# A change to a kernel

A Trainium2 kernel in Tile. Each change is traced through the code before it is run; then its result is given, and at the end why.

## The inputs

From the reference program:

~~~python
D_MODEL = 1024
BATCH = 1
SEQ = 512
DEPTH = 2
N_A = DEPTH // 2
N_B = DEPTH - N_A
HEAD_DIM = 64
MIX_WIDTH = D_MODEL
MEM_HEADS = 4
MEM_WIDTH = MEM_HEADS * HEAD_DIM
MEM_LEN = 256
CONV_CH = MIX_WIDTH - MEM_WIDTH
CONV_K = 3
NSA_HEADS = CONV_CH // HEAD_DIM
NSA_KV_GROUPS = 2
NSA_HPG = NSA_HEADS // NSA_KV_GROUPS
N_BRANCH = 3
NSA_Q_WIDTH = NSA_HEADS * HEAD_DIM
NSA_GATE_WIDTH = NSA_HEADS * N_BRANCH
CMP_LEN = 32
CMP_STRIDE = 16
CMP_HIDDEN = 256
SEL_BLOCK = 64
SEL_TOPK = 16
N_LOCAL_SEL = 2
WINDOW = 512
Q_BLOCK = 128
REL_BUCKETS = 32
REL_MAX_DIST = 1024
FF_DIM = 4 * D_MODEL
EPS = 1e-6
NEG = -1e30
FORCE_SCORE = 1e4
N_MIXERS = 2
N_MLA_LAYERS = (DEPTH + 1) // 2
N_DIFF_LAYERS = DEPTH // 2
MLA_NOPE = 128
MLA_ROPE = 64
MLA_V = 128
MLA_HEADS = D_MODEL // MLA_V
MLA_Q_LORA = 384
MLA_KV_LORA = 256
MLA_ROPE_THETA = 10000.0
DIFF_HEAD_DIM = 64
DIFF_HEADS = D_MODEL // (2 * DIFF_HEAD_DIM)
DIFF_ROT_DIM = DIFF_HEAD_DIM // 4
ROPE_THETA = 500000.0
D_FF = 4 * D_MODEL
def setup_inputs(seed=0):
    out = dict(first_inputs(seed))
    for name, value in second_inputs(seed + 1).items():
        if name != "x":
            out[name + "_2"] = value
    return out
def setup_inputs(seed=0):
    import zlib
    import numpy as np
    out = dict(_drawn_inputs(seed))
    spreads = {}
    factors = {'b_q_gain': 7.32,
     'kv_norm': 2.912,
     'k_gain': 7.903,
     'cmp_pos': 3.498,
     'mem_norm': 7.072,
     'mem_q_gain': 8.0,
     'mem_k_gain': 8.0,
     'mla_q_norm_2': 8.0,
     'mla_kv_norm_2': 8.0,
     'diff_lambda_q1_2': 3.583,
     'diff_lambda_q2_2': 8.0,
     'diff_lambda_k2_2': 8.0,
     'diff_subln_2': 21.617}
    for name, (base, spread) in spreads.items():
        noise = np.random.default_rng([zlib.crc32(name.encode()), seed]).standard_normal(out[name].shape)
        drawn = base * np.exp(spread * noise) if base else spread * noise
        out[name] = __import__('jax').numpy.asarray(drawn.astype(out[name].dtype))
    for name, factor in factors.items():
        out[name] = (out[name] * factor).astype(out[name].dtype)
    return out
~~~

## The kernel

This version passes the check below. Parts that the changes do not touch are left out, as marked.

~~~python
import math
from contextlib import ExitStack
import numpy as np
import concourse.bass as bass
import concourse.tile as tile
from concourse import mybir
from concourse._compat import with_exitstack
FT = mybir.dt.float32
FR = mybir.dt.float32r
I32 = mybir.dt.int32
AF = mybir.ActivationFunctionType
OP = mybir.AluOpType
# ... lines 13 to 15 left out
P = 128
S = 512
D = 1024
# ... lines 19 to 24 left out
MT = 4
@with_exitstack
def model_kernel(ctx: ExitStack, tc: tile.TileContext, I, out, tap=lambda *a: None, stop=0):
    nc = tc.nc
    cst = ctx.enter_context(tc.tile_pool(name="cst", bufs=1))
    strm = ctx.enter_context(tc.tile_pool(name="strm", bufs=3))
    prs = ctx.enter_context(tc.tile_pool(name="prs", bufs=6))
    big = ctx.enter_context(tc.tile_pool(name="big", bufs=6))
    wrk = ctx.enter_context(tc.tile_pool(name="wrk", bufs=5))
    sml = ctx.enter_context(tc.tile_pool(name="sml", bufs=22))
    psp = ctx.enter_context(tc.tile_pool(name="psp", bufs=3, space=PSUM))
# ... lines 36 to 39 left out
        return wrk.tile([P, 1024], FT, name=name, tag="w4")
    def small(w, name="st"):
        t = sml.tile([P, 12], FT, name=name, tag="st")
# ... lines 43 to 49 left out
        return psp.tile([P, 512], FT, name=name, tag=tag, bufs=2)
# ... lines 51 to 56 left out
    def bankT(name="pt"):
        return turn("T", name)
    def bankF(name="pf"):
        return bank("F", name)
    def bankB(name="po"):
        return bank("O", name)
    def bankST(name="pp"):
        return bankS(name + "s"), bankT(name + "t")
# ... lines 65 to 71 left out
    def split(h, l, src, scale=None):
        if scale is None:
# ... lines 74 to 80 left out
    nc.gpsimd.affine_select(ident, ident, pattern=[[1, P]], base=0, channel_multiplier=-1,
# ... lines 82 to 85 left out
    nc.gpsimd.memset(ndiv, -1.0 / D)
    x = cst.tile([P, MT, D], FT, name="x")
    def r16(name, dtype=FR):
        return big.tile([P, 4096], dtype, name=name, tag="r16")
    def new_xT(name="xT"):
        return tuple(r16(name + c).rearrange("p (k n) -> p k n", k=8) for c in "hl")
    def bcast_row(src, off, n, name="gb"):
        t = wrk.tile([P, 1024], FT, name=name, tag="gb", bufs=2)
# ... lines 94 to 102 left out
    def wraw(segs):
        raw = strm.tile([P, 1024], FT, name="raw", tag="raw")
        for c0, shape, src in segs:
            n = int(np.prod(shape))
            v = raw[:, c0:c0 + n]
# ... lines 108 to 111 left out
    def wload(segs, ncols, gain=None):
        raw = wraw(segs)
# ... lines 114 to 116 left out
        for a, g in enumerate(gains):
# ... lines 118 to 120 left out
    def wcols(src, ld, k, c0, n, base=0):
        return wload([(0, (n,), dram(src, base + k * P * ld + c0, [[ld, P], [1, n]]))], n)
    def wblk(src, ld, k0, nk, c0, n, base=0):
        h, l = wload([(0, (nk, n), dram(src, base + k0 * P * ld + c0, [[ld, P], [P * ld, nk], [1, n]]))], nk * n)
        return (h[:, :nk * n].rearrange("p (k n) -> p k n", k=nk),
                l[:, :nk * n].rearrange("p (k n) -> p k n", k=nk))
    def wblk_segs(src, ld, k0, nk, c0, n, base=0):
        return [(0, (nk, n), dram(src, base + k0 * P * ld + c0, [[ld, P], [P * ld, nk], [1, n]]))]
    def dense_a(nK, lhs, weights, chunks, evac, tail=4, ntok=MT, late=None, ahead=3, hook=None):
        nch = len(chunks)
        dst = {}
        def alloc(t):
            if t in dst:
                return
            if nch == 2:
                if t == 0:
                    rot["S"] = rot["T"] = 0
                dst[t] = list(bankST("acc")) if t < 3 else [bankB("acc"), bankB("acc")]
# ... lines 139 to 141 left out
        def step(k, t, cs=range(nch)):
# ... lines 143 to 145 left out
            for a, b, st, sp in ((lh, wh, k == 0, False), (lh, wl, False, False), (ll, wh, False, k == nK - 1)):
                for c in cs:
                    c0, c1 = chunks[c]
                    mm(dst[t][c][:, :c1 - c0], a, b[:, c0:c1], st, sp)
        head = max(0, nK - tail)
        k0 = 0
        if late is not None:
            k0 = min(ahead, nK)
            for k in range(k0):
                W[k] = weights(k)
            for t in range(ntok):
                if t == 2:
                    late()
                for k in range(k0):
                    step(k, t)
        for k in range(k0, head):
            W[k] = weights(k)
            for t in range(ntok):
                step(k, t)
        k0 = max(k0, head)
        for k in range(k0, nK):
            W[k] = weights(k)
        if hook:
            hook()
        for t in range(ntok):
            if nch == 2 and t == ntok - 1:
                for c in range(2):
                    for k in range(k0, nK):
                        step(k, t, (c,))
            else:
# ... lines 176 to 182 stand in the diff
                for k in range(nK):
                    w, xx = its[k // 4][p // 2], (xh, xl, xh)[p]
                    for m in range(2):
                        i = mm(ps[m][:, a:b], w[:, k % 4, m * P:(m + 1) * P], xx[:, k, a:b],
                               p == 0 and k == 0, p == 2 and k == nK - 1)
                        if p == 0 and k == 0:
                            firsts.append(i)
            return firsts
        def part(ps, its, a, b, after):
            firsts = []
            for m in range(2):
                for k in range(nK):
                    wh, wl = its[k // 4]
                    ch = wh[:, k % 4, m * P:(m + 1) * P]
                    cl = wl[:, k % 4, m * P:(m + 1) * P]
                    i = mm(ps[m][:, a:b], ch, xh[:, k, a:b], k == 0 and a == 0, False)
                    if k == 0:
                        if after:
                            order(i, after[m])
                        firsts.append(i)
                    mm(ps[m][:, a:b], ch, xl[:, k, a:b], False, False)
                    mm(ps[m][:, a:b], cl, xh[:, k, a:b], False, k == nK - 1)
            return firsts
        W = dict(pre or {})
        def load(u):
            if u < nU and u not in W:
                W[u] = [weights(u, k0) for k0 in range(0, nK, 4)]
        st = []
# ... lines 211 to 224 stand in the diff
                load(2)
            yield ps
        for u in range(2, nU):
            load(u)
            ps = bankST("pu")
            part(ps, W[u], 0, 512, None)
            if early:
                load(u + 1)
# ... lines 233 to 239 stand in the diff
            ks_ = slice(4 * a, 4 * a + 4)
            split(xT[0][:, ks_, ts_], xT[1][:, ks_, ts_], ps.rearrange("p (k n) -> p k n", k=4))
    def rms_rstd(src, n=D, eps=1e-6):
        sq = w4("sq")
        ss = small(1, "ss")
        nc.scalar.activation(sq[:, :n], src, AF.Square, accum_out=ss)
        return rstd_of(ss, 1, n, eps)
    def rms_norm(src, gb):
        r = rms_rstd(src)
        xn = w4("xn")
        if gb is None:
            nc.vector.tensor_scalar(xn, src, r, None, op0=OP.mult)
        else:
            nc.vector.scalar_tensor_tensor(xn, src, r, gb, op0=OP.mult, op1=OP.mult)
        return xn
    def next_xT(norm):
        box = {}
        def after(t, ps):
            if t == 0:
                box["xT"] = new_xT()
            if t > 0:
                to_xT(box["xT"], t - 1, box["src"])
            src = box["src"] = norm(t, ps)
            if t == MT - 1:
                box["late"] = lambda: to_xT(box["xT"], t, src, True)
        return after, box
# ... lines 266 to 268 left out
    def layer_norm(t, ps, gb, bb, alpha=ALPHA, dst=None):
        xt = x[:, t, :]
        st = small(4, "ln")
# ... lines 272 to 277 left out
        nc.scalar.activation(sq, xt, AF.Square, bias=nmu, accum_out=st[:, 3:4])
        xg = w4("xg")
        nc.vector.scalar_tensor_tensor(xg, xt, nmu, gb, op0=OP.add, op1=OP.mult)
        r = rstd_of(st[:, 3:4], 1, D, 1e-5)
        for c in (slice(0, 512), slice(512, D)) if dst is not None else (slice(0, D),):
            nc.vector.scalar_tensor_tensor(xt[:, c], xg[:, c], r, bb[:, c], op0=OP.mult, op1=OP.add)
            if dst is not None:
                nc.sync.dma_start(dst[:, c], xt[:, c])
    def head_norm(dst, src, nh, eps=1e-6, np_=P):
        sq = w4("hsq")[:np_]
        nc.scalar.activation(sq[:, :nh * 64], src, AF.Square)
        ss = small(nh, "hss")[:np_]
        nc.vector.reduce_sum(ss, sq[:, :nh * 64].rearrange("p (h d) -> p h d", d=64), axis=AX.X)
        r = rstd_of(ss, nh, 64, eps)
        nc.vector.tensor_tensor(dst.rearrange("p (h d) -> p h d", d=64),
                                src.rearrange("p (h d) -> p h d", d=64),
                                r[:, :, None].to_broadcast([np_, nh, 64]), op=OP.mult)
# ... lines 295 to 306 left out
    def params():
# ... lines 308 to 310 left out
        for keys, src, cnt, dup in ((("mkg0", "mkg1"), "mem_k_gain", 2, 2), (("mqg0", "mqg1"), "mem_q_gain", 2, 2),
# ... lines 312 to 315 left out
            off = D if src == "mix_norm" else 0
# ... lines 317 to 319 left out
            for a, key in enumerate(keys):
                r0[key] = n + a
            n += cnt
        gps = bankB("gps")
# ... lines 324 to 341 left out
    def pipeline(units, lags, extras=None, fills=None, started=0, post=None):
        extras, fills = extras or {}, fills or {}
        end = len(units) + max(lags)
        assert max(list(extras) + list(fills) + [0]) < end
        for s in range(min(list(extras) + [0]), end):
            for e in extras.get(s, ()):
                e()
            for i, lag in enumerate(lags):
                if (started if i == 0 else 0) <= s - lag < len(units):
                    units[s - lag][i]()
# ... lines 352 to 383 left out
    def probs_T(half, z):
        h, l = pair("pt")
# ... lines 386 to 388 left out
        for a in range(half + 1):
            T = bankT("pT")
            skip = P if a == half else 0
            for c in range(2):
                kt = 2 * a + (1 - c if skip else c)
                for b in range(2):
                    c0 = c * 256 + b * P
                    if c0 >= skip:
                        nc.tensor.transpose(T[:, c0:c0 + P], z[:, b, kt * P:(kt + 1) * P], ident)
# ... lines 398 to 403 left out
    def av(o, vs, pt, nkt, first=True, last=True):
        for kt in range(nkt):
            vh, vl = vs(kt)
            ph, pl = pt(kt)
            mm(o, vh, ph, first and kt == 0, False)
            mm(o, vh, pl, False, False)
            mm(o, vl, ph, False, last and kt == nkt - 1)
    def av_stack(o, vs, pt, nkt, first=True, last=True):
        for kt in range(nkt):
            ph, pl = pt(kt)
            mm(o, vs(kt), ph, first and kt == 0, False)
# ... lines 415 to 420 left out
    def mem_norms():
        gb = bcast_row(I["mem_norm"], 0, D)
# ... lines 423 to 426 left out
    def mem_kv(L, mT):
# ... lines 428 to 430 left out
        its = {}
        def weights(k):
            if k % 2 == 0:
                its[k // 2] = wblk(I["mem_w_kv"], 512, k, 2, 0, 512, base=L * D * 512)
# ... lines 435 to 437 left out
        def evac(t, ps):
            head_norm(kn[:, t, :256], ps[0][:, :256], 4)
            split(v[:, t, :, 0, :], v[:, t, :, 1, :], ps[0][:, 256:].rearrange("p (h d) -> p h d", h=4))
        dense_a(8, lambda k, t: (mT[0][:, k, t * P:(t + 1) * P], mT[1][:, k, t * P:(t + 1) * P]),
                weights, [(0, 512)], evac, ntok=2)
        def finish():
            T = bankB("mkT").rearrange("p (a n) -> p a n", a=2)
# ... lines 445 to 448 left out
            stack(kv[:, :, 0, :], kv[:, :, 1, :], T, f"mkg{L}")
            return ks, v
        return finish
    def mem_attention(L, qm, ks, v, oT):
        qs = []
        for a in range(2):
            T = bankB("mqT"), bankB("mqT")
            dup_T(T, dup_heads(qm[:, :, a * P:(a + 1) * P]))
            h, l = pair("mq")
            h, l = (v.rearrange("p (b n) -> p b n", b=2) for v in (h, l))
            for b in range(2):
                split(h[:, b, :], l[:, b, :], T[b], gcol(f"mqg{L}"))
            qs.append((h, l))
        units = []
        for i in range(0, MT, 2):
            for a in range(2):
                st = {}
                def first(i=i, a=a, st=st):
                    qh, ql = qs[a]
                    mx, sm, rc = small(4, "mmx"), small(4, "msm"), small(4, "mrc")
                    z = w4("mz").rearrange("p (a n) -> p a n", a=4)
                    for b in range(2):
                        sp = bankS("ms").rearrange("p (i n) -> p i n", i=2)
                        prev = None
                        for d in range(2):
                            qc = slice((i + d) * P, (i + d + 1) * P)
                            m1 = mm(sp[:, d, :], qh[:, b, qc], ks[:, 2 * a + b, :], d == 0, False)
                            if prev is not None:
                                order(m1, prev)
                            prev = mm(sp[:, d, :], ql[:, b, qc], ks[:, 2 * a + b, :], False, d == 1)
                        nc.vector.tensor_reduce(mx[:, 2 * b:2 * b + 2], sp, axis=AX.X, op=OP.max, negate=True)
                        for d in range(2):
                            c = 2 * b + d
                            nc.scalar.activation(z[:, c, :], sp[:, d, :], AF.Exp, bias=mx[:, c:c + 1],
                                                 accum_out=sm[:, c:c + 1])
                    nc.vector.reciprocal(rc, sm)
# ... lines 485 to 492 stand in the diff
                        for kt in range(2):
                            for d in range(2):
# ... lines 495 to 507 stand in the diff
    def wrounds(src, ld, c0, n, key=None):
        its = {}
        nk = 1024 // n
        def weights(k):
            b = k // nk
            if b not in its:
                m = min(nk, 8 - b * nk)
                its[b] = wload([(0, (m, n), dram(src, b * nk * P * ld + c0, [[ld, P], [P * ld, m], [1, n]]))], m * n,
                               [gcol(key, b * nk + a) for a in range(m)] if key else None)
            h, l = its[b]
            a = (k % nk) * n
            return h[:, a:a + n], l[:, a:a + n]
        return weights
    def mem_q(xT, weights, hook=None):
        qm = w4("qm").rearrange("p (t n) -> p t n", t=MT)
        dense_a(8, xT_lhs(xT), weights, [(0, 256)], tail=8,
                evac=lambda t, ps: head_norm(qm[:, t, :], ps[0], 4), hook=hook)
        return qm
    C2 = [(0, 512), (512, 1024)]
    def w_out(src, base, oT, after, ks=range(8)):
        lhs = xT_lhs(oT)
        dense_a(len(ks), lambda k, t: lhs(ks[k], t), lambda k: wcols(src, D, ks[k], 0, D, base=base), C2, after)
    def w_out_part(src, base, oT, ks, alpha=None):
        lhs = xT_lhs(oT)
        todo = []
        W = {}
        def load(c, k):
            if c < 2 and (c, k) not in W:
                h, l = wblk(src, D, k, 2, c * 512, 512, base=base)
                for a in range(2):
                    W[c, k + a] = h[:, a, :], l[:, a, :]
        for c in range(2):
            for t in range(MT):
                def unit(c=c, t=t):
# ... lines 542 to 546 left out
                    ps = bankF("wo")
                    for k in ks:
                        (xh, xl), (wh, wl) = lhs(k, t), W[c, k]
                        mm(ps, xh, wh, k == ks[0], False)
                        mm(ps, xh, wl, False, False)
                        mm(ps, xl, wh, False, k == ks[-1])
                    xc = x[:, t, c * 512:(c + 1) * 512]
                    if alpha is None:
# ... lines 555 to 557 left out
                todo.append(unit)
        return todo
    def seven(buf, k0, src, base, first, alpha):
        a11, a12, a21, a22 = (buf[:, 4 * k:4 * k + 4, 256 * t:256 * t + 256] for t, k in ((0, 0), (0, 1), (1, 0), (1, 1)))
        slots = [r16("rw", FT).rearrange("p (s k n) -> p s k n", s=4, k=2) for _ in range(2)]
# ... lines 563 to 565 left out
        st = {}
        def load(b, kh, nh):
            for i in range(2):
                nc.sync.dma_start(b[i], dram(src, base + (k0 + 4 * kh + 2 * i) * P * D + nh * 512,
                                             [[D, P], [P * D, 2], [1, 512]]))
# ... lines 571 to 578 left out
        def product(key, b, a, op, fresh, rows, cols):
# ... lines 580 to 585 left out
            def products():
                if fresh:
                    bank[key] = [(bankF if key == "A" else bankB)("s" + key) for _ in range(2)]
                ps = bank[key]
                ah, al = o["a"]
                for k in range(4):
                    bh, bl = (v[:, k % 2, :] for v in o["b"][k // 2])
                    for n, (p, q) in enumerate(((ah, bh), (ah, bl), (al, bh))):
                        for t in range(2):
                            mm(ps[t], p[:, k, t * P:(t + 1) * P], q, fresh and k == 0 and n == 0, k == 3 and n == 2)
            def evacuation():
                for t in range(2):
                    xc = x[:, 2 * rows + t, cols * 512:cols * 512 + 512]
                    if first and alpha is not None and (rows, cols) not in seen:
# ... lines 600 to 606 left out
        def op5():
            minus(b11, b12, b11)
            st["s"] = quarter()
            nc.vector.tensor_add(st["s"], a21, a22)
            load(b21, 1, 0)
        def op6():
            minus(b11, b22, b11)
            nc.vector.tensor_sub(st["s"], st["s"], a11)
        def op3():
            nc.vector.tensor_sub(st["s"], a12, st["s"])
        def op7():
            minus(b12, b22, b12)
            st["s3"] = quarter()
            nc.vector.tensor_sub(st["s3"], a11, a21)
        def loads():
            load(b11, 0, 0)
            load(b12, 0, 1)
        return loads, [product("A", b11, a11, lambda: load(b22, 1, 1), True, 0, 0),
                       product("B", b11, "s", op5, True, 1, 1),
                       product("A", b11, "s", op6, False, 0, 1),
                       product("B", b22, "s", op3, False, 0, 1),
                       product("A", b12, "s3", op7, False, 1, 1),
                       product("B", b21, a12, None, True, 0, 0),
                       product("A", b21, a22, lambda: minus(b21, b21, b11), False, 1, 0)]
    def mlp(L, box, w_up, w_down, after, hook=None, tail=3, alpha=None):
# ... lines 632 to 638 stand in the diff
        r2 = None
        for u in range(16):
            if u % 4 == 0:
                if u:
                    loads, todo = seven(r2, 2 * u - 8, w_down, wd, u == 4, alpha)
                    loads()
                r2 = r16("r2", FT).rearrange("p (k n) -> p k n", k=8)
            ps = next(ups)
            rr = w4("rr").rearrange("p (a n) -> p a n", a=2)
            for m in range(2):
                nc.scalar.activation(rr[:, m, :], ps[m], AF.Relu)
                nc.vector.scalar_tensor_tensor(r2[:, (2 * u) % 8 + m, :], ps[m], 0.0, rr[:, m, :],
                                               op0=OP.max, op1=OP.mult)
            for _ in range(2 if u % 4 < 3 else 1):
                if todo:
                    operands, products, evacuation = todo.pop(0)
                    operands()
                    for e in last:
                        e()
                    products()
                    last[:] = [evacuation]
        for e in last:
            e()
        rot["on"] = True
        rs = {}
# ... lines 664 to 675 left out
        dense_a(8, lhs, lambda k: wcols(w_down, D, 24 + k, 0, D, base=wd), C2, after, tail=tail, hook=hook)
# ... lines 677 to 725 left out
    def a_segs(u, k0):
        return wblk_segs(I["a_w_in"], 2560, k0, 4, (768, 1536, 0)[u % 3] + u // 3 * 256, 256)
    def halves(t):
        return t[0].rearrange("p (k n) -> p k n", k=4), t[1].rearrange("p (k n) -> p k n", k=4)
    for t in range(2):
        nc.sync.dma_start(x[:, t, :], I["x"][0, t * P:(t + 1) * P, :])
        if t == 0:
            gb = bcast_row(I["mix_norm"], 0, D)
    raws = [wraw(a_segs(0, k0)) for k0 in (0, 4)]
    for t in range(2, MT):
        nc.sync.dma_start(x[:, t, :], I["x"][0, t * P:(t + 1) * P, :])
    raws.append(wraw(a_segs(1, 0)))
# ... lines 738 to 746 left out
    xT = new_xT()
    xl, rs0 = [], []
    def norm_in(t, n):
        r = rs0[t]
        xn = w4("xn")
        for c in range(n):
            cs = slice(c * (D // n), (c + 1) * (D // n))
            nc.vector.scalar_tensor_tensor(xn[:, cs], x[:, t, cs], r, gb[:, cs], op0=OP.mult, op1=OP.mult)
        xl.append(xn)
    def cut_in(t, pss, low):
        ts_ = slice(t * P, (t + 1) * P)
        for a, ps in enumerate(pss):
            ks_ = slice(4 * a, 4 * a + 4)
            src = ps.rearrange("p (k n) -> p k n", k=4)
            if low:
                nc.vector.tensor_sub(xT[1][:, ks_, ts_], src, xT[0][:, ks_, ts_].bitcast(FT))
            else:
                last = nc.scalar.activation(xT[0][:, ks_, ts_], src, AF.Copy)
        return None if low else last
    def turn_in(t):
        pss = bankST("xt")
        for a, ps in enumerate(pss):
            for k in range(4):
                c0 = (4 * a + k) * P
                i = nc.tensor.transpose(ps[:, k * P:(k + 1) * P], xl[t][:, c0:c0 + P], ident)
        return pss, i
    rs0.append(rms_rstd(x[:, 0, :]))
    norm_in(0, 2)
    rs0.append(rms_rstd(x[:, 1, :]))
    gps = bankB("gr"), bankB("gr"), bankF("gr")
    cols = (0, 512), (512, 1024), (1024, 1248)
    for ps, (c0, c1) in zip(gps, cols):
        mm(ps[0:NH, :c1 - c0], tab, oh[0:33, c0:c1], True, True)
    t0, i0 = turn_in(0)
    i1 = cut_in(0, t0, False)
    order(nc.scalar.activation(prw[0][0], raws[0], AF.Copy), i1)
    norm_in(1, 2)
    t1, i1 = turn_in(1)
    cut_in(0, t0, True)
    i2 = cut_in(1, t1, False)
    cut_in(1, t1, True)
    order(nc.scalar.activation(prw[1][0], raws[1], AF.Copy), i2)
    for n in range(2):
        i3 = nc.vector.tensor_sub(prw[n][1], raws[n], prw[n][0].bitcast(FT))
    for ps, (c0, c1) in zip(gps, cols):
        order(nc.scalar.activation(gs[:, c0:c1], ps[0:NH, :c1 - c0], AF.Copy), i2)
    nc.scalar.activation(prw[2][0], raws[2], AF.Copy)
    for t in range(2, MT):
        rs0.append(rms_rstd(x[:, t, :]))
    nc.vector.tensor_sub(prw[2][1], raws[2], prw[2][0].bitcast(FT))
    norm_in(2, 1)
    split(*prw[3], wraw(a_segs(1, 4)))
    norm_in(3, 1)
    def tables():
        pc = bankB("cb")
        for m in range(31):
            o = 640 + 16 * (30 - m)
            nc.tensor.transpose(pc[:, m * NH:(m + 1) * NH], gs[:, o:o + P], ident[0:NH, 0:NH])
        nc.vector.tensor_copy(cbias[:, :, 0:31].rearrange("p h m -> p m h"),
                              pc[:, :31 * NH].rearrange("p (m h) -> p m h", h=NH))
    pre = {u: [halves(prw[2 * u + a]) for a in range(2)] for u in range(2)}
# ... lines 808 to 814 stand in the diff
            m0["m"] = mem_norms()
        if n == 1:
            mT = r16("mT").rearrange("p (s k n) -> p s k n", s=2, k=8)
            m0["T"] = mT[:, 0], mT[:, 1]
            for t in range(2):
                to_xT(m0["T"], t, m0["m"][t])
            m0["q"] = mem_q(xT, wrounds(I["a_w_in"], 2560, 2304, 256))
        if n == 2:
# ... lines 823 to 836 stand in the diff
        pc = next(zu)
        if j == 0:
            params()
        cs = w4("cs").rearrange("p (a n) -> p a n", a=2)
        for m in range(2):
            nc.scalar.activation(cs[:, m, :], pc[m], AF.Copy)
        side(3 * j)
        pu = next(zu)
        for m in range(2):
            nc.vector.tensor_tensor(cs[:, m, :], pu[m], cs[:, m, :], op=OP.mult)
        yv = w4("yv").rearrange("p (a n) -> p a n", a=2)
        for m in range(2):
            k = 2 * j + m
            nc.vector.tensor_scalar(yv[:, m, :], cs[:, m, :], gcol("conv", 12 + k), None, op0=OP.mult)
            nc.vector.scalar_tensor_tensor(yv[:, m, 1:], cs[:, m, :S - 1], gcol("conv", 6 + k), yv[:, m, 1:],
                                           op0=OP.mult, op1=OP.add)
            nc.vector.scalar_tensor_tensor(yv[:, m, 2:], cs[:, m, :S - 2], gcol("conv", k), yv[:, m, 2:],
                                           op0=OP.mult, op1=OP.add)
        side(3 * j + 1)
        pb = next(zu)
        for m in range(2):
            nc.vector.tensor_tensor(yv[:, m, :], pb[m], yv[:, m, :], op=OP.mult)
        split(oT[0][:, 2 * j:2 * j + 2, :], oT[1][:, 2 * j:2 * j + 2, :], yv)
        side(3 * j + 2)
    nc.sync.dma_start(gd, gs[:, :640])
    tap("oT0h", oT[0].bitcast(FT))
    tap("oT0l", oT[1].bitcast(FT))
    gb = bcast_row(I["mlp_norm"], 0, D)
# ... lines 865 to 869 left out
    after, box = next_xT(res_norm(gb))
    w_out(I["w_out"], 0, oT, after)
    tap("x0", x)
    after, box2 = next_xT(res_norm(None))
# ... lines 874 to 877 left out
            raw = strm.tile([P, 1024], FT, name="raw", tag="raw").rearrange("p (k n) -> p k n", k=4)
            nc.sync.dma_start(raw, dram(I["cmp_w1"], k * P * 256, [[256, P], [P * 256, 4], [1, 256]]))
            split(cw[0][:, k:k + 4, :], cw[1][:, k:k + 4, :], raw)
    mlp(0, box, I["w_up"], I["w_down"], after, load_cw)
# ... lines 882 to 884 left out
    xT = box2["xT"]
# ... lines 886 to 892 left out
    def evac_kv(c0, b):
        def evac(t, ps):
            if c0:
                nc.scalar.activation(kvt[:, t, 0:256], ps[0][:, :256], AF.Copy)
            head_norm(kvt[:, t, 256 + b * P:256 + (b + 1) * P], ps[0][:, c0:c0 + P], 2)
            split(vv[:, t, b, :, 0, :], vv[:, t, b, :, 1, :],
                  ps[0][:, c0 + P:c0 + 2 * P].rearrange("p (g d) -> p g d", g=2))
        return evac
    def evac_q2(t, ps):
        head_norm(qt[:, t, 512:768], ps[0][:, 0:256], 4)
# ... lines 903 to 905 left out
    def stack_keys(b):
        T = bankB("kT"), bankB("kT")
# ... lines 908 to 910 left out
    def compress(b):
# ... lines 912 to 917 left out
        uT = bankB("uT"), bankB("uT")
# ... lines 919 to 931 left out
        hp = bankB("hid")[:, :256]
        for k in range(16):
            if b == 0:
                w1h, w1l = (c[:, k, :] for c in cw)
            else:
                if k % 4 == 0:
                    w1 = wblk(I["cmp_w1"], 256, k, 4, 0, 256, base=2048 * 256)
# ... lines 939 to 952 left out
        T = bankB("hT")
        for a in range(2):
            nc.tensor.transpose(T[:, a * 64:(a + 1) * 64], u2[:, a * P:(a + 1) * P], ident[:64, :64])
        op = bankB("cp")
        if b == 0:
# ... lines 958 to 961 left out
            head_norm(kc[:, 0:64], op[:64, :64], 1, np_=64)
            nc.vector.tensor_copy(kc[:, 64:128], kc[:, 0:64])
            yield
            T = bankB("kcT")
            nc.tensor.transpose(T[:, :64], kc, ident[:64, :64])
            split(kcs[:, 0, :], kcs[:, 1, :], T[:, :64], gcol("kg0"))
        else:
# ... lines 969 to 972 left out
            for g in range(2):
                for a in range(2):
                    i = mm(op[:, g * 64:(g + 1) * 64], ht[:, a * 2 + g, :, :].rearrange("p r c -> p (r c)"),
                           w2[:, a, :], g == 0 and a == 0, a == 1)
                    if prev is not None:
# ... lines 978 to 986 left out
    c0_, c1_ = compress(0), compress(1)
    units = []
    extras = {}
    def at(step, fn):
        extras.setdefault(step, []).append(fn)
    nq = [kvn[:, 2176:3712], None]
    for n_, u in enumerate((4, 5, 0, 1, 2, 3)):
        g = u // 3
        pu = {}
        def prep1(u=u, g=g, pu=pu, n_=n_):
# ... lines 997 to 1000 left out
            for t in range(MT):
                nc.tensor.transpose(T[:, t * P:(t + 1) * P], qt[:, t, u * P:(u + 1) * P], ident)
# ... lines 1003 to 1010 left out
        def prep2(u=u, g=g, pu=pu):
            sc = bankB("sc")
            prev = None
            for j in range(2):
                for ir in range(MT):
# ... lines 1016 to 1018 left out
                    m1 = mm(o, q, kcs[:, 0, g * 32:(g + 1) * 32], prev is None, False)
                    if prev is not None:
# ... lines 1021 to 1054 left out
        at(8 * n_ - (5 if n_ == 0 else 5), prep1)
        at(8 * n_ - (3 if n_ == 0 else 3), prep2)
        at(8 * n_ - 1, prep3)
        for j in range(2):
            for half in range(2):
                pts = {}
                for b in range(2):
                    st = {}
                    def first(u=u, g=g, j=j, half=half, b=b, st=st, pu=pu):
# ... lines 1064 to 1067 left out
                        z, rc = soft_half(half, scores, lambda i: falling(pu["strip"][:, j, :nkeys(i)]), 1.0)
                        hcol = (2 * u + j) * 3 + 1 + b
                        scale_half(half, z, rc, [gates[:, 2 * half + a, hcol:hcol + 1] for a in range(2)])
                        st["z"] = z
                    def turned(half=half, st=st):
                        st["pt"] = probs_T(half, st["z"])
                    def second(u=u, g=g, j=j, half=half, b=b, st=st, pu=pu, pts=pts):
                        pt = st["pt"]
                        if b == 0:
                            pts["o"] = bankB("no")[:, :256]
                        ob = pts["o"]
                        av_stack(ob, lambda kt: vv[:, kt, b, g].rearrange("p s d -> p (s d)"), pt, 2 * half + 2,
                                 first=b == 0, last=False)
                        if b == 1:
                            c0 = half * 256
                            mm(ob, vcs[:, g, j].rearrange("p s d -> p (s d)"), pu["pc"][:, c0:c0 + 256], False, True)
                            p0 = slice(j * 64, j * 64 + 64)
                            unstack(*(o[p0, u, c0:c0 + 256].rearrange("p (t n) -> p t n", t=2) for o in oT),
                                    ob.rearrange("p (t n) -> p t n", t=2),
                                    qt[p0, 2 * half:2 * half + 2, u * P:(u + 1) * P])
                    units.append((first, turned, second))
    rnd = [wrounds(I["w_kv_shared"], 768, 0, 512, "kvn"), wrounds(I["w_kv_shared"], 768, 512, 256, "kvn"),
           wrounds(I["b_w_in"], 1060, 804, 256, "mixn"), wrounds(I["b_w_in"], 1060, 512, 292, "mixn"),
           *(wrounds(I["b_w_in"], 1060, c * 256, 256, "mixn") for c in range(2))]
    def rnd_pre(n, ks=(0, 2)):
# ... lines 1093 to 1101 stand in the diff
    qt = qtv[:, :MT * 768].rearrange("p (t n) -> p t n", t=MT)
# ... lines 1103 to 1123 stand in the diff
    tap("vcs", vcs.bitcast(FT))
    tap("cbias", cbias)
    mu = []
# ... lines 1127 to 1133 stand in the diff
    at(50, lambda: rot.update(on=False))
    pipeline(units, (0, 2, 3), extras, fills, 1)
    rot["on"] = True
    tap("oT1h", oT[0].bitcast(FT))
    tap("oT1l", oT[1].bitcast(FT))
    after, box = next_xT(res_norm(bcast_row(I["mlp_norm"], D, D)))
    w_out(I["w_out"], D * D, oT, after, range(4))
    tap("x2", x)
    def norm(t, ps):
        add_res(t, ps)
        return x[:, t, :]
    after, box2 = next_xT(norm)
    mlp(1, box, I["w_up"], I["w_down"], after)
    xT = box2["xT"]
    tap("x3", x)
    if stop == 2:
        return
    rotary()
    def ln_rows(kind, L):
        return (bcast_row(I[f"ln_{kind}_g_2"], L * D, D), bcast_row(I[f"ln_{kind}_b_2"], L * D, D))
    def ln_next(rows_, alpha=ALPHA):
        def norm(t, ps):
            layer_norm(t, ps, *rows_, alpha)
            return x[:, t, :]
        return next_xT(norm)
    cmask = cst.tile([P, NH * 56], FT, name="cmask", tag="bias")[:, :512]
    nc.gpsimd.memset(cmask, 0.0)
    nc.gpsimd.affine_select(cmask[:, 384:], cmask[:, 384:], pattern=[[-1, P]], base=0, channel_multiplier=1,
# ... lines 1162 to 1170 left out
    def lat_evac(t, ps):
# ... lines 1172 to 1174 left out
        for a, (src, n) in enumerate(((ps[0], 384), (ps[1][:, :256], 256))):
            ss = small(1, "lss")
            nc.scalar.activation(sq[:, a * 384:a * 384 + n], src, AF.Square, accum_out=ss)
            r.append(rstd_of(ss, 1, n, 1e-6))
# ... lines 1179 to 1181 left out
        latp.append((t, c))
# ... lines 1183 to 1187 left out
    def lat_T(t, c):
        Ta, Tb = bankST("latT")
# ... lines 1190 to 1198 left out
    dense_a(8, xT_lhs(xT), lat_w, [(0, 384), (384, 704)], lat_evac, late=box2["late"])
# ... lines 1200 to 1202 left out
    units = []
    extras = {}
    qr4 = {}
    def rope_q(g4):
# ... lines 1207 to 1212 left out
        dense_a(3, lambda k, t: tuple(c[:, k, t * P:(t + 1) * P] for c in cTv),
                lambda k: tuple(w[:, k * 256:(k + 1) * 256] for w in wr), [(0, 256)], evac)
        qr4[g4] = qr
    for hp in range(4):
        gp = {}
        def values(hp=hp, gp=gp):
# ... lines 1219 to 1223 left out
            dense_a(2, lambda k, t: tuple(c[:, 3 + k, t * P:(t + 1) * P] for c in cTv),
# ... lines 1225 to 1232 left out
        if hp % 2 == 0:
            at(4 * hp - 6, lambda hp=hp: rope_q(hp // 2))
        at(4 * hp - 2, values)
        at(4 * hp - 2, queries)
        for hh in range(2):
            h = 2 * hp + hh
            ph = {}
            def head(h=h, ph=ph):
# ... lines 1241 to 1243 left out
                ps = bankST("qk")
                for m, ks_ in ((0, (0, 1, 2)), (1, (3, 4))):
                    for n_, k in enumerate(ks_):
# ... lines 1247 to 1254 left out
            at(4 * hp + 2 * hh - 3, head)
            for half in range(2):
                st = {}
                def first(hp=hp, hh=hh, half=half, st=st, ph=ph, gp=gp):
# ... lines 1259 to 1270 left out
                def turned(half=half, st=st):
                    st["pt"] = probs_T(half, st["z"])
                def second(h=h, hh=hh, half=half, st=st, gp=gp):
                    pt = st["pt"]
                    ob = bankB("lo")[:, :256]
                    v = gp["v"]
                    hc = slice(hh * P, (hh + 1) * P)
                    av(ob, lambda kt: (v[:, 0, kt, hc], v[:, 1, kt, hc]), pt, 2 * half + 2)
                    c0 = half * 256
                    split(oT[0][:, h, c0:c0 + 256], oT[1][:, h, c0:c0 + 256], ob)
                units.append((first, turned, second))
    fills = {}
    for n, e in enumerate(w_out_part(I["mla_w_o_2"], 0, oT, range(4), ALPHA)):
        fills.setdefault(10 + n, []).append(e)
    at(10, lambda: rot.update(on=False))
    pipeline(units, (0, 1, 2), extras, fills)
    rot["on"] = True
    tap("oT2h", oT[0].bitcast(FT))
    after, box = ln_next(ln_rows("mix", 0), 1.0)
    w_out(I["mla_w_o_2"], 0, oT, after, range(4, 8))
    tap("x4", x)
    after, box2 = ln_next(ln_rows("ffn", 0), 1.0)
    mlp(0, box, I["ffn_w_up_2"], I["ffn_w_down_2"], after, alpha=ALPHA)
    xT = box2["xT"]
# ... lines 1295 to 1298 left out
    for a, key in enumerate(("q1", "k1", "q2", "k2")):
# ... lines 1300 to 1312 left out
    def diff_w(n, half):
        if n < 12 and (n, half) not in dw:
            dw[n, half] = wblk(I["diff_w_qkv_2"], 3072, 4 * half, 4, n % 3 * D + n // 3 * 256, 256)
    def diff_round(r, bank):
# ... lines 1317 to 1320 left out
        for part in range(3):
            for t in range(MT):
                def unit(part=part, t=t):
# ... lines 1324 to 1333 left out
                    for k in range(8):
                        wh, wl = (w[:, k % 4, :] for w in dw[n, k // 4])
                        mm(ps, xT[0][:, k, ts_], wh, k == 0, False)
                        mm(ps, xT[0][:, k, ts_], wl, False, False)
                        mm(ps, xT[1][:, k, ts_], wh, False, k == 7)
# ... lines 1339 to 1344 left out
                todo.append(unit)
# ... lines 1346 to 1356 left out
    for n in (0, 1, 2, 4, 5, 6, 3, 7, 8, 9, 10, 11):
        if n == 3:
            box2["late"]()
        rounds[0][2][n]()
    oT = new_xT("oT")
    units = []
    extras = {}
    fills = {}
    for r in range(1, 4):
        def fill(r=r, n=0):
            if n == 0:
                rounds.append(diff_round(r, lambda t: bankF("df")))
# ... lines 1369 to 1372 left out
    for n, e in enumerate(w_out_part(I["diff_w_o_2"], 0, oT, range(4), ALPHA)):
        fills.setdefault(10 + n, []).append(e)
    pend = []
    for h in range(8):
        ph = {}
        def head(h=h, ph=ph):
            qk, ph["v"], _ = rounds[h // 2]
            hc = slice(h % 2 * P, (h % 2 + 1) * P)
            T = bankST("dqT")
# ... lines 1382 to 1385 left out
            T = bankB("dkT")
# ... lines 1387 to 1391 left out
        for half in range(2):
            st = {}
            def first(h=h, half=half, st=st, ph=ph):
                (qh, ql), k2 = ph["q"], ph["k"]
                zs = []
                for s in range(2):
# ... lines 1398 to 1401 left out
                    zs.append(soft_half(half, scores, mask_of, 0.125))
# ... lines 1403 to 1409 left out
            def turned(half=half, st=st):
                st["pt"] = probs_T(half, st["z"])
            def second(h=h, half=half, st=st, ph=ph):
                pt = st["pt"]
                ob = bankB("do")
                v = ph["v"]
                hc = slice(h % 2 * P, (h % 2 + 1) * P)
                av(ob[:, :256], lambda kt: (v[:, 0, kt, hc], v[:, 1, kt, hc]), pt, 2 * half + 2)
                w = w4("dn").rearrange("p (a n) -> p a n", a=4)
                nc.scalar.activation(w[:, 0, :], ob[:, :256], AF.Square)
                for b in range(2):
                    mm(ob[:, 256 + b:257 + b], w[:, 0, b * P:(b + 1) * P], ones[:, 0:1], True, True)
                r = rstd_of(ob[:, 256:258], 2, P, 1e-6)
                def third():
                    for b in range(2):
                        nc.tensor.transpose(ob[:, 256 + b * P:256 + (b + 1) * P], r[:, b:b + 1].to_broadcast([P, P]), ident)
                    nc.scalar.activation(w[:, 2, :], ob[:, 256:], AF.Copy)
                    nc.vector.tensor_tensor(w[:, 3, :], ob[:, :256], w[:, 2, :], op=OP.mult)
                    c0 = half * 256
                    split(oT[0][:, h, c0:c0 + 256], oT[1][:, h, c0:c0 + 256], w[:, 3, :], gcol("sub"))
                pend.append(third)
            units.append((first, turned, second))
        at(2 * h - 1, head)
# ... lines 1433 to 1435 left out
    pipeline(units, (0, 1, 2), extras, fills, post=finish)
# ... lines 1437 to 1439 left out
    after, box = ln_next(ln_rows("mix", 1), 1.0)
# ... lines 1441 to 1445 left out
    mlp(1, box, I["ffn_w_up_2"], I["ffn_w_down_2"], after, tail=4, alpha=ALPHA)
# ... lines 1447 to 1462 left out
_INS = ['x', 'mem', 'mix_norm', 'a_w_in', 'a_conv_w', 'b_w_in', 'b_q_gain', 'kv_norm', 'w_kv_shared', 'k_gain',
        'cmp_pos', 'cmp_w1', 'cmp_w2', 'rel_bias', 'mem_norm', 'mem_w_kv', 'mem_q_gain', 'mem_k_gain', 'w_out',
        'mlp_norm', 'w_up', 'w_down', 'positions_2', 'ln_mix_g_2', 'ln_mix_b_2', 'mla_w_dq_2', 'mla_q_norm_2',
# ... lines 1466 to 1468 left out
def kernel(**inputs):
# ... lines 1470 to 1475 left out
    arrays, I = {}, {}
    for name, a in data.items():
        arrays[f"in_{name}_dram"] = a
        I[name] = nc.dram_tensor(f"in_{name}_dram", a.shape, mybir.dt.from_np(a.dtype), kind="ExternalInput").ap()
    out = nc.dram_tensor("out_0_dram", (1, S, D), FT, kind="ExternalOutput").ap()
# ... lines 1481 to 1484 left out
~~~

## The check

Each version is built for the chip and then run in the instruction-level simulator with its race detector on. The run must end, and the outputs must be finite and agree with the reference within bounds. A version can fail by a data race, a semaphore race, a deadlock, NaN or inf, wrong values, a read of memory that it has not written, or a refusal by the build. The simulator fills memory that was never written with NaN and refuses most reads of bytes that still belong to an earlier tile. Tile gives a tile its slot at its first write; tiles of one tag take their slots in the order in which the code first writes them, while other ready work may be reordered; a deadlock over slots is found when the kernel is built.

## Change 1, to the kernel above

~~~diff
--- before.py
+++ after.py
@@ -176,7 +176,7 @@
                 for k in range(k0, nK):
                     step(k, t)
             evac(t, [dst[t][c][:, :c1 - c0] for c, (c0, c1) in enumerate(chunks)])
-    def dense_b(xh, xl, nK, nU, weights, late, early, pre=None, early_late=False):
+    def dense_b(xh, xl, nK, nU, weights, late, early, pre=None, early_late=None):
         def part_first(ps, its, a, b):
             firsts = []
             for p in range(3):
@@ -211,14 +211,13 @@
         for u in range(2):
             load(u)
             if u == 1 and early_late:
-                late()
+                early_late()
             ps = bankST("pu")
             if pre and u in pre:
                 st.append((ps, part_first(ps, W[u], 0, 256)))
             else:
                 st.append((ps, part(ps, W[u], 0, 256, None)))
-        if not early_late:
-            late()
+        late()
         for u, (ps, f) in enumerate(st):
             part(ps, W[u], 256, 512, f)
             if u == 1 and early:
@@ -233,7 +232,9 @@
             yield ps
     def to_xT(xT, t, src, late=False):
         ts_ = slice(t * P, (t + 1) * P)
-        for a, ps in enumerate((bankB("xt"), bankB("xt")) if late else bankST("xt")):
+        if late is True:
+            late = (bankB, bankB)
+        for a, ps in enumerate([b("xt") for b in late] if late else bankST("xt")):
             for k in range(4):
                 c0 = (4 * a + k) * P
                 nc.tensor.transpose(ps[:, k * P:(k + 1) * P], src[:, c0:c0 + P], ident)
@@ -485,8 +486,7 @@
                     for d in range(4):
                         nc.gpsimd.tensor_scalar(z[:, d, :], z[:, d, :], rc[:, d:d + 1], 1.0, op0=OP.mult, op1=OP.mult)
                     st["z"] = z
-                def second(i=i, a=a, st=st):
-                    c0 = i * P
+                def turned(st=st):
                     h, l = pair("mpt")
                     for b in range(2):
                         T = bankT("mT")
@@ -495,13 +495,16 @@
                                 o = kt * 256 + d * P
                                 nc.tensor.transpose(T[:, o:o + P], st["z"][:, 2 * b + d, kt * P:(kt + 1) * P], ident)
                         split(h[:, b * 512:(b + 1) * 512], l[:, b * 512:(b + 1) * 512], T)
-                    h, l = (v.rearrange("p (b k n) -> p b k n", b=2, k=2) for v in (h, l))
+                    st["pt"] = [v.rearrange("p (b k n) -> p b k n", b=2, k=2) for v in (h, l)]
+                def second(i=i, a=a, st=st):
+                    c0 = i * P
+                    h, l = st["pt"]
                     for b in range(2):
                         ob = bankB("mo")[:, :256]
                         av_stack(ob, lambda kt: v[:, kt, 2 * a + b].rearrange("p s d -> p (s d)"), lambda kt: (h[:, b, kt], l[:, b, kt]), 2)
                         p0 = slice(b * 64, b * 64 + 64)
                         unstack(oT[0][p0, 6 + a, c0:c0 + 256], oT[1][p0, 6 + a, c0:c0 + 256], ob, st["z"][p0, b, :])
-                units.append((first, second))
+                units.append((first, turned, second))
         return units
     def xT_lhs(xT):
         return lambda k, t: (xT[0][:, k, t * P:(t + 1) * P], xT[1][:, k, t * P:(t + 1) * P])
@@ -632,7 +635,7 @@
         xT = box["xT"]
         wd = L * 4096 * D
         ups = dense_b(xT[0], xT[1], 8, 16,
-                      lambda u, k0: wblk(w_up, 4096, k0, 4, u * 256, 256, base=L * D * 4096), box["late"], True, early_late=True)
+                      lambda u, k0: wblk(w_up, 4096, k0, 4, u * 256, 256, base=L * D * 4096), lambda: None, True, early_late=box["late"])
         rot["on"] = False
         todo = []
         last = []
@@ -808,7 +811,8 @@
     oT = new_xT("oT")
     zu = dense_b(xT[0], xT[1], 8, 9,
                  lambda u, k0: wblk(I["a_w_in"], 2560, k0, 4, (768, 1536, 0)[u % 3] + u // 3 * 256, 256),
-                 lambda: [to_xT(xT, t, xl[t], True) for t in (2, 3)], True, pre)
+                 lambda: to_xT(xT, 3, xl[3], (bankB, bankB)), True, pre,
+                 lambda: to_xT(xT, 2, xl[2], (bankF, bankF)))
     m0 = {}
     def side(n):
         if n == 0:
@@ -823,14 +827,15 @@
             m0["kv"] = mem_kv(0, m0["T"])
         if n == 3:
             m0["u"] = mem_attention(0, m0["q"], *m0["kv"](), oT)
-            m0["u"][0][0]()
-        if 4 <= n <= 6:
+        if 5 <= n <= 8:
+            m0["u"][n - 5][2]()
+        if 3 <= n <= 6:
             m0["u"][n - 3][0]()
+        if 4 <= n <= 7:
             m0["u"][n - 4][1]()
-        if n == 6:
+        if n == 7:
             m0["kv1"] = mem_kv(1, m0["T"])
-        if n == 7:
-            m0["u"][3][1]()
+        if n == 8:
             m0["kv1"] = m0["kv1"]()
             tables()
     for j in range(3):
@@ -1093,9 +1098,9 @@
         return lambda: [rnd[n](k) for k in ks]
     dense_a(8, xT_lhs(xT), rnd[0], [(0, 512)], evac_kv(256, 0), late=box2["late"], ahead=4, hook=rnd_pre(1))
     dense_a(8, xT_lhs(xT), rnd[1], [(0, 256)], evac_kv(0, 1), tail=8, hook=rnd_pre(2))
-    qm = mem_q(xT, rnd[2], rnd_pre(3, (0, 3)))
     next(c0_)
     next(c1_)
+    qm = mem_q(xT, rnd[2], rnd_pre(3, (0, 3)))
     next(c0_)
     kd = r16("kd").rearrange("p (b g s n) -> p b g s n", b=2, g=2, s=2)
     qtv = r16("qt", FT)
@@ -1103,21 +1108,21 @@
     gates = qtv[:, 3072:3216].rearrange("p (t n) -> p t n", t=MT)
     stack_keys(0)
     dense_a(8, xT_lhs(xT), rnd[3], [(0, 292)], evac_q2)
-    next(c0_)
     next(c1_)
-    rnd_pre(4, (0, 4))()
     for e in extras.pop(-5):
         e()
-    dense_a(8, xT_lhs(xT), rnd[4], [(0, 256)], lambda t, ps: head_norm(qt[:, t, 0:256], ps[0], 4))
+    next(c0_)
+    rnd_pre(4, (0, 4))()
+    next(c1_)
     next(c0_)
     next(c1_)
     units[0][0]()
     stack_keys(1)
-    rnd_pre(5, (0, 4))()
+    dense_a(8, xT_lhs(xT), rnd[4], [(0, 256)], lambda t, ps: head_norm(qt[:, t, 0:256], ps[0], 4))
     for e in extras.pop(-3):
         e()
+    rnd_pre(5, (0, 4))()
     dense_a(8, xT_lhs(xT), rnd[5], [(0, 256)], lambda t, ps: head_norm(qt[:, t, 256:512], ps[0], 4))
-    next(c1_)
     oT = new_xT("oT")
     tap("qt", qt)
     tap("gates", gates)
@@ -1127,7 +1132,7 @@
     at(1, lambda: mu.extend(mem_attention(1, qm, *m0["kv1"], oT)))
     for n in range(4):
         at(2 * n + 3, lambda n=n: mu[n][0]())
-        at(3 * n + 5, lambda n=n: mu[n][1]())
+        at(3 * n + 5, lambda n=n: (mu[n][1](), mu[n][2]()))
     fills = {}
     for n, e in enumerate(w_out_part(I["w_out"], D * D, oT, (4, 5, 6, 7))):
         fills[18 + 4 * n] = [e]
~~~

### Trace

1. Hunks in diff order.
 - `dense_b`: `early_late` becomes a callable, run at `u == 1` before that unit's `bankST("pu")`. `late()` is now unconditional.
 - `to_xT`: `late` may be a pair of bank functions.
 - `mem_attention`: `second` is split into `turned` (`pair("mpt")`, `bankT`) and `second` (`bankB`, `unstack`).
 - `mlp`: passes `lambda: None` and `early_late=box["late"]`.
 - `zu`: token 3 goes through `bankB` in `late`, token 2 through `bankF` twice in `early_late`.
 - `side`: unit stages are spread over n = 3..8; `mem_kv(1)` moves from 6 to 7, its finish and `tables()` from 7 to 8.
 - Layer B: `mem_q`, the `next(...)` calls and the rounds are reordered.
 - Pipeline: `mu[n][1]` and `mu[n][2]` are called together.

2. `mlp`: is the behaviour altered? At `u == 1` `box["late"]()` runs, as before. `late()` is then a no-op, as the skipped call was. `box["late"]` passes `True`, which becomes `(bankB, bankB)`. Equal to the old code.

3. `zu` arguments: positions are late, early=True, pre, early_late. They match the signature. Unit 0 writes columns 0:256 from tokens 0 and 1. Token 2 is columns 256:384 and token 3 is 384:512; both are written before `part(ps, W[u], 256, 512, f)`. The data order is right.

4. `zu` banks: can `bankF` be free at `u == 1`? PSUM has 8 banks, and `bank` gives each tag `bufs=2`: S, T, F and O fill it. The body of `turn` is left out. What it must do can be partly read from `dense_a`: with two chunks it resets `rot["S"] = rot["T"] = 0`, then takes `bankST` for t = 0, 1, 2 and `bankB` twice for t = 3. With nK = 8 and tail 4 all four tokens accumulate together, so 8 banks are live. Three S turns and three T turns must cover S, S, T, T, F, F. With `rot["on"]` the turn is therefore a cycle of three in which one place is F.

5. Is `rot["on"]` true at `zu`? The initial value is left out. The first `w_out(I["w_out"], 0, oT, after)` already needs the rotation, and no printed line before it sets `rot["on"]`. `mlp` has to switch it off explicitly. So on from the start is the likely reading; a hidden line could still say otherwise.

6. Which place is F? The printed prologue takes `bankF("gr")` first, then `turn_in(0)`, `turn_in(1)`, then `pu` of units 0 and 1. The `gr` copies are ordered after `i2`, the cut of `t1`. If `turn_in(0)` or `turn_in(1)` took two F banks, one would wait on `gr`, and `gr` on that very cut: the passing code could not build. So under a rotation the first two turns are S/T and the third, `pu` of unit 0, is F and F. Unit 1 returns to S and T.

7. Following that in the new code: unit 0's two tiles hold both F slots, first written by `part_first(ps, W[0], 0, 256)`. Then `early_late()` asks for two F tiles for token 2. They need unit 0's tiles released, which needs their readers `nc.scalar.activation(cs[:, m, :], pc[m], AF.Copy)`. Those need the second half `part(ps, W[0], 256, 512, f)`, which reads `xT` columns 256:384. Those columns are written by the `split` out of the two F tiles being waited for. This is a cycle of data, not mere queue order, so no reordering breaks it. The old code used `bankB` here, whose `gr` tiles are released by copies that need only `i2`. If the rotation were off, both `pu` pairs would be S/T and F would need only the `gr` copy, which closes cleanly.

8. `mem_attention` split: `st["pt"]` is set in `turned` and read in `second`. In `side`, unit 0 runs at 3, 4, 5 and unit 3 at 6, 7, 8, each stage in order. The `m0` caller uses indices 0, 1, 2; the pipeline calls 1 then 2. No caller is left with the old pair.

9. `prs` slots, seen from the pair side. `prw[0..3]` are four live pairs in the passing code, so six pairs per pool is the reading (the body of `pair` is left out). At n = 7: unit 3's `mpt` 1, the early-loaded `W[8]` 2, the `mem_kv` tail (k = 4..7, two `wblk`) 2, total 5 without the tiles `ks` and `v` of `mem_kv`. `qs` was last read at n = 6. At n = 5: `qs` 2, `mpt` 1, `W` 2, total 5 without the tiles `ks` and `v` of `mem_kv`. So counted, these fit.

10. `w4` slots (5): at n = 6, z2, z3 and `cs`; `yv` of the previous round is already split. At n = 7: z3, `yv`, `kn`, `hsq`, total 4, since `second` of unit 2 comes first and frees z2. At n = 5: z1, z2, `cs`, `yv`, total 4. No shortage. `mT` lives one side step longer, and no r16 tile is printed as taken in between.

11. Layer B generators: `c0_` gets 4 `next` calls before and 4 after the change; `c1_` likewise 4 and 4. Neither is exhausted early. `prep1` for u = 4 reads `qt` columns 512:768, written by `evac_q2`, which is earlier. `prep2` reads `kcs`, written in the last step of `c0_`, still before `extras.pop(-3)`. Rounds 4 and 5 write `qt` 0:256 and 256:512, read only by later units. The 2 `rnd_pre(4)` pairs are now held across compress steps, beside the `ks`, `v` pair of `mem_kv(1)`, within 6. A PSUM tile of `compress` held over its second yield would have to share the two slots of `bankB` with the tiles of `stack_keys`; some of its yields stand in left-out lines.

12. `qm` is taken after the first two compress steps instead of before them, and is read at step 1 as before. `tables()` at n = 8 still precedes `pipeline` and the `gd` transfer.

13. Weighing: every hunk but one closes. The `bankF` pair for token 2 closes only if the rotation is off at `zu`. The printed lines favour it being on, and then unit 0 sits on F and F and the slot cycle of step 7 is certain on every schedule, found at the build. The unseen body of `turn` and the initial `rot` keep a pass quite possible. The forecast is a deadlock.

Verdict before the run: it deadlocks (chance of passing: 46 in 100).

### Result

The version deadlocked.

~~~text
DeadlockException: Deadlock detected!
Tile cmask_10911 (needed by I-10912, InstMemset from kernel.py::1165) is waiting for a slot of tag 'bias' of pool 'cst' (bufs=1); all of that tag's slots are held by cbias_106.
Tile xt_252 (needed by I-254, InstMatmult from kernel.py::240) is waiting for a slot of tag 'F' of pool 'psp' (bufs=2); all of that tag's slots are held by pus_202, put_203.
Tile wh_524 (needed by I-526, InstActivation from kernel.py::74) is waiting for a slot of tag 'wh' (without tag= or offset=, a tile's tag is its name) of pool 'prs' (bufs=6); all of that tag's slots are held by wh_100, wh_102, wh_104, wh_473, wh_479, wh_98.
Tile raw_726 (needed by I-727, InstDMACopy from kernel.py::110) is waiting for a slot of tag 'raw' (without tag= or offset=, a tile's tag is its name) of pool 'strm' (bufs=3); all of that tag's slots are held by raw_522, raw_528, raw_720.
Tile strip_5322 (needed by I-5323, InstDMACopy from kernel.py::1013) is waiting for a slot of tag 'gb' of pool 'wrk' (bufs=2); all of that tag's slots are held by gb_1652, gb_399.
If the tiles on a line above must be live at the same time, raise bufs= for their tag or give some of them another tag.
  line 1486, in kernel: with tile.TileContext(nc) as tc:
~~~

## Trying a fix

Step 7 found this fault: `xt_252` is token 2's tile on tag `F`, and its two slots are held by unit 0's `pus_202` and `put_203`. The repair must supply slots that release without `early_late`; `bankB` does, since only the `gr` copies hold `O`.

~~~diff
--- before.py
+++ after.py
@@ -813,5 +813,5 @@
                  lambda u, k0: wblk(I["a_w_in"], 2560, k0, 4, (768, 1536, 0)[u % 3] + u // 3 * 256, 256),
                  lambda: to_xT(xT, 3, xl[3], (bankB, bankB)), True, pre,
-                 lambda: to_xT(xT, 2, xl[2], (bankF, bankF)))
+                 lambda: to_xT(xT, 2, xl[2], (bankB, bankB)))
     m0 = {}
     def side(n):
~~~

Token 2 now waits only for the `gr` copies on `O`, which need no second half of unit 0; token 3 takes the same two slots after the splits of token 2, as in the passing code. Token 2 still turns before unit 1. No count of live tiles rises. The other lines of the message look like waits behind this cycle. The remaining risk is the reordered layer B, where left-out bodies of `compress` and the preloaded pairs may hide a second deadlock. Chance of passing: 72 in 100.

The patched version passed the check.

The run confirms that the deadlock is gone and that the rest of the change, the reordered layer B included, builds and passes with it; no hunk was tested alone, and the patched version was not run on a chip. The patch cures the fault. It gives up the separate slots for token 2, so token 3 again waits for token 2's splits. No other tag was tried for token 2.

## Why change 1 failed

A tile waits at its first write until its tag has a free slot, as the lines of the message show. If the holders can be read out only after work that needs the waiting tile's data, no order of issue breaks the cycle. Before the change both late tokens went through `bankB`, whose tiles do not depend on the second half of unit 0. The other lines of the message were consequences, since none remained once this cycle was gone.

On a chip. The build stops while the instructions are being ordered, so no program exists and nothing reaches a chip.

The trace in hindsight. Step 7 decided it, on the placement inferred in steps 4 to 6.

Step 6 overreaches: "If `turn_in(0)` or `turn_in(1)` took two F banks, one would wait on `gr`, and `gr` on that very cut". The `gs` copies are ordered after `i2`, which is the cut of `t1`; for `turn_in(0)` it is not that cut. The conclusion about unit 0 still stands, since the message shows `pus_202` and `put_203` on tag `F`.

Two details of later steps are wrong, without effect on the forecast. Step 10 counts `cs` and `yv` at n = 5, yet in the printed order `cs` is last read before `side(3 * j + 1)` and `yv` is split before `side(3 * j + 2)`, so that count is too high. Step 11 says that `prep1` for u = 4 reads `qt` columns 512:768; `u * P:(u + 1) * P` is 512:640, which lies inside what `evac_q2` writes.

Steps 4 to 6 rested on the left-out body of `turn` and the initial `rot`; the result settles that the rotation was on. Steps 9 to 11 rest partly on left-out lines, and their exact counts are not measured. The patched version kept all that they examine and passed, so no deadlock over slots arises there, and the doubt in step 11 about `compress` tiles is closed for this order.

To carry over. When a tile request is moved between the two halves of a split accumulation, find which tag the open accumulators really hold, rotation included, and ask whether finishing them needs the data that the new tile carries.
